# Decoder stack: gated linear attention, convolutional feed-forward, attention with sinks

A Trainium2 kernel in Tile, and a series of changes to it. Each change is traced through the code, then its result is given.

The kernel projects normalised input with three split `F32R` matmuls per K-tile, and a job list, `ORDER`, walks four groups of heads through key, query, value, solve, level and scan jobs. Gated head rows go to `yd` in DRAM or stay in `gated`, are split into `yh` and `yl`, and are multiplied by `a_w_out` into the residual rows `hT`, which `h_pairs` names again in pairs. The feed-forward down projection uses `seven_products`, a seven-multiplication block scheme written as a generator with three steps. SBUF rows and PSUM banks are tagged tiles with fixed slot counts (`ROWS`, `PAIRS`, `BANKS`), and Tile derives the waits from the reads and writes of each tile. Weights pass through two `stage` slots, with `st3` as a third for the down projection, and are cast to a high and a low part.

## The inputs

The reference program's inputs, by name, type and shape:

~~~text
x: float32 [1, 512, 1024]
a_norm_w: float32 [1, 1024]
a_w_in: float32 [1, 1024, 6176]
a_conv_w: float32 [1, 4, 4096]
a_a_log: float32 [1, 16]
a_dt_bias: float32 [1, 16]
a_out_norm_w: float32 [1, 128]
a_w_out: float32 [1, 2048, 1024]
kv_norm_w: float32 [1024]
w_kv: float32 [1024, 512]
b_norm_w: float32 [1, 1024]
b_w_q: float32 [1, 1024, 1024]
b_sinks: float32 [1, 16]
b_w_o: float32 [1, 1024, 1024]
rel_bias_table: float32 [32, 16]
ffn_norm_w: float32 [2, 1024]
ffn_w_up: float32 [2, 1024, 5632]
ffn_conv_w: float32 [2, 3, 5632]
ffn_conv_b: float32 [2, 5632]
ffn_w_down: float32 [2, 2816, 1024]
final_norm_w: float32 [1024]
~~~

## The kernel

This version passes the check below. Parts that the changes do not touch are left out, as marked.

~~~python
from contextlib import ExitStack
import concourse.bass as bass
import concourse.tile as tile
from concourse import mybir
from concourse.masks import make_identity
from concourse._compat import with_exitstack
F32 = mybir.dt.float32
F32R = mybir.dt.float32r
BF16 = mybir.dt.bfloat16
AF = mybir.ActivationFunctionType
ALU = mybir.AluOpType
AX = mybir.AxisListType
PSUM = bass.MemoryType.PSUM
DRAM = bass.MemoryType.DRAM
P = 128
T = 512
NC = T // P
D = 1024
KD = D // P
EPS = 1e-6
NEG = -1e30
HQK = 8
HV = 16
DFF = 2816
NF = DFF // P
ORDER = [
    "K01 B0 P00 P01 I00 I01@-1 V00 I02@-1 I03 Q00 Q01 A00@-3 T01 V01 A01 R0@1 T00 V02 V03 L00@5 L01@8",
    "C00@-6 C01@5 C02@-5 C03 K10@-3 K11 B1 P10 P11@-1 I10 N0@-10 I11@8 I12@5 Q10 I13@3 Q11 R1@2 z z z",
    "z V12 A11 T10 T11@3 A10 V10 V11 z V13 L10 L11@1 g@3 g C10 C11 g@-2 C12 C13 K20 K21 B2 P20 P21",
    "I20@-8 N1@-10 g@2 I21 I22 Q20 I23@2 Q21 z R2 A21 z z T20 A20 V20 V21 V22 V23 g T21 L20 L21 g g g",
    "C20 C21 C22 C23@-3 z K30 K31@5 B3 N2@-6 P30@-8 P31 I30 I31 I32 z@-1 I33 Q30 Q31 R3 A31@8 z@-1 z",
    "A30 T30 V30 V31 V32 T31@5 V33 g L31 g L30 g@-5 g C30@8 C31 C32 C33@8 N3@3 z g@2 z z g@2 g z g",
]
SHIFT = {"R": 7, "B": -31, "g": -44, "K": -1, "N": 8, "C": -2, "P": -3, "I": -1, "A": 1, "L": -4, "T": -4}
@with_exitstack
def kernel_body(
    ctx: ExitStack,
    tc: tile.TileContext,
    x,
    a_norm_w,
    a_w_in,
    a_conv_w,
    a_a_log,
    a_dt_bias,
    a_out_norm_w,
    a_w_out,
    kv_norm_w,
    w_kv,
# ... lines 49 to 61 left out
):
    nc = tc.nc
    V, S, G, PE, SP = nc.vector, nc.scalar, nc.gpsimd, nc.tensor, nc.sync
    cp = ctx.enter_context(tc.tile_pool(name="const", bufs=1))
    cp.tile([P, 40], F32, name="gap_x")
    dp = ctx.enter_context(tc.tile_pool(name="scratch", bufs=1, space=DRAM))
    cnt = [0]
    def nm(s):
        cnt[0] += 1
        return f"{s}_{cnt[0]}"
    wpool = ctx.enter_context(tc.tile_pool(name="weights", bufs=1, side="right"))
    psum = ctx.enter_context(tc.tile_pool(name="ps", bufs=1, space=PSUM))
    BANKS = {"d": 3, "g": 2, "s": 2, "p": 1}
    main = ctx.enter_context(tc.tile_pool(name="main", bufs=1))
    PAIRS = {"sy": 4, "nt": 2, "kT": 2, "qT": 2, "at": 2, "ktok": 2, "vt": 2, "pz": 2, "m32": 1}
    ROWS = {
        "xh": 8,
        "xl": 8,
        "acc": 2,
        "sz": 2,
        "va": 2,
        "dt": 4,
        "ol": 1,
        "zl": 1,
# ... lines 86 to 93 left out
    def row(tag, dt=F32, n=T):
        return main.tile([P, n], dt, tag=tag, bufs=ROWS[tag], name=nm(tag))
    def pair(tag, dt=F32):
        return main.tile([P, 2, T], dt, tag=tag, bufs=PAIRS[tag], name=nm(tag))
    def bank(tag):
        return psum.tile([P, T], F32, tag=tag, bufs=BANKS[tag], name=nm(tag))
    def const(shape, dt=F32, s="c"):
        return cp.tile(list(shape), dt, name=nm(s))
    def load_stage(w, r0, kt, c0):
        st = wpool.tile([P, 8, 256], F32, tag="stage", bufs=2, name=nm("stage"))
        SP.dma_start(st[:, :kt, :], tiles_of(w, r0, kt, c0))
        return st
    def tiles_of(w, r0, kt, c0):
        return w[r0 : r0 + kt * P, c0 : c0 + 256].rearrange("(k p) c -> p k c", p=P)
    def cast(st, kt, half, m=P):
        hi = wpool.tile([P, 8, P], F32R, tag="whi", bufs=3, name=nm("whi"))
        lo = wpool.tile([P, 8, P], F32R, tag="wlo", bufs=3, name=nm("wlo"))
        src = st[:, :kt, half * P : half * P + m]
        S.copy(hi[:, :kt, :m], src)
        V.tensor_tensor(lo[:, :kt, :m], src, hi[:, :kt, :m].bitcast(F32), op=ALU.subtract)
        return hi, lo
    def load_rows(w, tags):
        rows = [row(t)[:].rearrange("p (k c) -> p k c", k=2) for t in tags]
        for i, r in enumerate(rows):
            SP.dma_start(r, tiles_of(w, 2 * i * P, 2, 0))
        return rows
    def cast_rows(rows, half):
        w = weights()
        for i, r in enumerate(rows):
            cast_to(w, 2 * i, r[:, :, half * P : half * P + P])
        return w
    def weights():
        return [wpool.tile([P, 8, P], F32R, tag=t, bufs=3, name=nm(t)) for t in ("whi", "wlo")]
    def cast_to(w, at, src):
        n = src.shape[1]
        hi, lo = [t[:, at : at + n, :] for t in w]
        S.copy(hi, src)
        V.tensor_tensor(lo, src, hi.bitcast(F32), op=ALU.subtract)
    def mm3(ps, w, kt, xh, xl, first=True, last=True, m=P):
        hi, lo = w
        done = []
        for k in range(kt):
            PE.matmul(ps, hi[:, k, :m], xh[k], start=first and k == 0, stop=False)
            PE.matmul(ps, hi[:, k, :m], xl[k][:], start=False, stop=False)
            done.append(PE.matmul(ps, lo[:, k, :m], xh[k], start=False, stop=last and k == kt - 1))
        return done
    def split(src, hi, lo):
        S.copy(hi[:], src)
        V.tensor_tensor(lo[:], src, hi[:].bitcast(F32), op=ALU.subtract)
    def split_scaled(src, col, hi, lo):
        S.activation(hi[:], src, AF.Identity, scale=col)
        V.scalar_tensor_tensor(lo[:], src, col, hi[:].bitcast(F32), op0=ALU.mult, op1=ALU.subtract)
    def behind(later, earlier):
        info = mybir.DependencyInfo(mybir.DependencyClass.NoSync, mybir.DependencyReason.DATA)
        tc.add_manual_dep(later.ins, earlier.ins.name, info, reason="order of issue")
    def together(makes, *after):
        first = None
        for make in makes:
            if first is None:
                first = make()
                for a in after:
                    behind(first, a)
            else:
                with tc.high_priority(JUMP):
                    behind(make(), first)
    JUMP = 4000000
    def turn_row(ps, src, *after):
        cut = [slice(c * P, (c + 1) * P) for c in range(NC)]
        together([lambda cs=cs: PE.transpose(ps[:, cs], src[:, cs], ident[:]) for cs in cut], *after)
    xs = []
    for c in range(NC):
        xt = main.tile([P, D], F32, tag="sy", bufs=4, name=nm("xt"))
# ... lines 166 to 168 left out
    first = wpool.tile([P, 8, 256], F32, tag="stage", bufs=2, name=nm("stage"))
# ... lines 170 to 183 left out
    S.activation(warm[:], epsc[:], AF.Sqrt)
    def columns(parts, n, s, q=SP, tag="acc", place="g"):
        st = row(tag, n=P)
        r = 0
        for ap in parts:
            k = ap.shape[0]
            q.dma_start(st[r : r + k, :], ap)
            r += k
        ps = bank(place)
        PE.transpose(ps[:, :n], st[:n, :], ident[:n, :n])
        t = const([P, n], s=s)
        V.tensor_copy(t[:], ps[:, :n])
        return t
# ... lines 197 to 208 left out
    NA, NFFN, NKV, NB, CB = 0, 8, 24, 32, 40
    for c in range(NC):
        junk = main.tile([P, D], F32, tag="nt", bufs=2, name=nm("junk"))
# ... lines 212 to 226 left out
    def conv_silu(ps, t, o):
        acc = row("acc")
        S.activation(acc[:], ps[:], AF.Identity, scale=cw_c[:, 96 + t : 97 + t])
        for d in range(1, 4):
            col = cw_c[:, 32 * (3 - d) + t : 32 * (3 - d) + t + 1]
            V.scalar_tensor_tensor(acc[:, d:], ps[:, : T - d], col, acc[:, d:], op0=ALU.mult, op1=ALU.add)
        S.activation(o, acc[:], AF.Silu)
        return o
    st = [{} for _ in range(4)]
    passes = {}
    def project(c0, i):
        if c0 not in held_stage:
            held_stage[c0] = load_stage(win, 0, 8, c0)
        ps = bank("d")
        passes[c0 + P * i] = mm3(ps[:], cast(held_stage[c0], 8, i), KD, xh, xl)
        return ps
    def key_proj(g, i):
        if i == 0:
            st[g]["k"] = pair("kT")
        conv_silu(project(HQK * P + 256 * g, i), 8 + 2 * g + i, st[g]["k"][:, i, :])
    key_proj(0, 0)
    wpool.tile([P, 120], F32, tag="gap", bufs=1, name="gap_w")
    QKV = 2 * HQK * P + HV * P
    gst = wpool.tile([P, 8, 256], F32, tag="stage", bufs=2, name=nm("gst"))
# ... lines 251 to 263 left out
    R = row("sz")
# ... lines 265 to 315 left out
    def hc(ap):
        return ap.rearrange("p c h -> p h c")
# ... lines 318 to 330 left out
    Xg = main.tile([P, 4, T], F32, tag="Xg", bufs=1, name="Xg")
# ... lines 332 to 341 left out
    nd = dp.tile([4, 4, NC, 4, 32, 32], F32, name="nd")
    td = dp.tile([4, 4, NC, 4, 32, 32], F32, name="td")
    od = dp.tile([4, P, NC, T], F32, name="od")
    zd = dp.tile([HV, P, T], F32, name="zd")
    yd = dp.tile([HV, P, T], F32, name="yd")
# ... lines 347 to 359 left out
    def key_norms(g):
        pr = slice(2 * g, 2 * g + 2)
        st[g]["kk"] = pair("m32")
        for i in range(2):
            kT = st[g]["k"][:, i, :]
            ps = bank("g")
            cut = [slice(c * P, (c + 1) * P) for c in range(NC)]
            together([lambda cs=cs: PE.matmul(ps[:, cs], kT[:, cs], kT[:, cs], start=True, stop=True) for cs in cut])
            S.copy(st[g]["kk"][:, i, :], ps[:])
            diag = row("va")
            d3 = diag[:].rearrange("p (c t) -> p c t", c=NC)
            V.tensor_tensor(
                d3,
                ps[:].rearrange("p (c t) -> p c t", c=NC),
                ident[:].unsqueeze(1).to_broadcast([P, NC, P]),
                op=ALU.mult,
            )
            V.tensor_reduce(sse[:, 0, 2 * g + i, :], d3, axis=AX.X, op=ALU.add)
        V.tensor_scalar(sse[:, 0, pr, :], sse[:, 0, pr, :], EPS, None, op0=ALU.add)
        V.reciprocal(rk2[:, pr, :], sse[:, 0, pr, :])
        S.activation(nk[:, pr, :], sse[:, 0, pr, :], AF.Sqrt)
        for i in range(2):
            hs = slice(4 * g + 2 * i, 4 * g + 2 * i + 2)
            V.tensor_tensor(
                brk[:, hs, :],
                beta_t[:, hs, :],
                rk2[:, 2 * g + i : 2 * g + i + 1, :].to_broadcast([P, 2, NC]),
                op=ALU.mult,
            )
            V.tensor_tensor(kap[:, hs, :], brk[:, hs, :], egd[:, hs, :], op=ALU.mult)
    def key_products(g, i):
        st[g]["nt", i] = pair("nt")
        for j in range(2):
            hh = 2 * i + j
            h = 4 * g + hh
            ps = bank("g")
            PE.matmul(ps[:], skr[:, h : h + 1].to_broadcast([P, P]), gr, start=True, stop=False)
            PE.matmul(
                ps[:].rearrange("p (c t) -> p c t", c=NC),
                identr[:],
                mnegr[:].unsqueeze(1).to_broadcast([P, NC, P]),
                start=False,
                stop=True,
            )
            dt = row("dt")
            for c in range(NC):
                cs = slice(c * P, (c + 1) * P)
                S.activation(dt[:, cs], ps[:, cs], AF.Exp, bias=ngc[:, h, c : c + 1])
            d3 = dt[:].rearrange("p (c t) -> p c t", c=NC)
            V.tensor_tensor(d3, d3, brk[:, h, :].unsqueeze(2).to_broadcast([P, NC, P]), op=ALU.mult)
            nt = st[g]["nt", i][:, j, :]
            V.tensor_tensor(nt, st[g]["kk"][:, i, :], dt[:], op=ALU.mult)
            for b in range(4):
                bs = slice(32 * b, 32 * b + 32)
                SP.dma_start(
                    nd[g, hh, :, b, :, :].rearrange("n s c -> s n c"),
                    nt[bs, :].rearrange("p (n c) -> p n c", n=NC)[:, :, bs],
                )
            st[g]["dt", hh] = dt
    def query_proj(g, i):
        if i == 0:
            st[g]["q"] = pair("qT")
        conv_silu(project(256 * g, i), 2 * g + i, st[g]["q"][:, i, :])
    def query_norms(g):
        for i in range(2):
            ps = bank("g")
            junk = row("va")
            turn_row(ps, st[g]["q"][:, i, :])
            for c in range(NC):
                cs = slice(c * P, (c + 1) * P)
                S.activation(junk[:, cs], ps[:, cs], AF.Square, accum_out=sse[:, 1, 2 * g + i, c : c + 1])
        pr = slice(2 * g, 2 * g + 2)
        V.tensor_scalar(sse[:, 1, pr, :], sse[:, 1, pr, :], EPS, None, op0=ALU.add)
    def query_products(g, i):
        pq = bank("g")
        k, q = st[g]["k"][:, i, :], st[g]["q"][:, i, :]
        cut = [slice(c * P, (c + 1) * P) for c in range(NC)]
        together([lambda cs=cs: PE.matmul(pq[:, cs], k[:, cs], q[:, cs], start=True, stop=True) for cs in cut])
        at = pair("at")
        for j in range(2):
            V.tensor_tensor(at[:, j, :], pq[:], st[g]["dt", 2 * i + j][:], op=ALU.mult)
            st[g]["at", 2 * i + j] = at[:, j, :]
    def key_tokens(g, i):
        ps = bank("g")
        turn_row(ps, st[g]["k"][:, i, :])
        kt = pair("ktok")
        for j in range(2):
            V.tensor_tensor(
                kt[:, j, :].rearrange("p (c t) -> p c t", c=NC),
                ps[:].rearrange("p (c t) -> p c t", c=NC),
                kap[:, 4 * g + 2 * i + j, :].unsqueeze(2).to_broadcast([P, NC, P]),
                op=ALU.mult,
            )
            st[g]["kt", 2 * i + j] = kt[:, j, :]
    def value_proj(g, hh):
        i, j = hh // 2, hh % 2
        v = row("va")
        conv_silu(project(2 * HQK * P + 512 * g + 256 * i, j), 16 + 4 * g + hh, v[:])
        if j == 0:
            st[g]["vt", i] = pair("vt")
        ps = bank("g")
        turn_row(ps, v)
# ... lines 462 to 466 left out
    def solve(g, part):
        if part == 0:
            N = main.tile([64, 32, 32], F32, tag="sy", bufs=4, name=nm("sN"))
            Tm = main.tile([64, 32, 32], F32, tag="sy", bufs=4, name=nm("sT"))
# ... lines 471 to 495 left out
    def levels(g, pr):
        Yt = pair("sy")
        X = Xg[:, 2 * pr : 2 * pr + 2, :]
# ... lines 499 to 602 left out
    def out_norms(g):
# ... lines 604 to 616 left out
        V.reciprocal(f_c[:, hs, :], f_c[:, hs, :])
    def gate_proj(h):
        ps = project(QKV + 256 * (h // 2), h % 2)
        sz = row("sz")
        S.activation(sz[:], ps[:], AF.Silu)
        SP.dma_start(zd[h], sz[:])
    gated = {}
    def gate(h):
        ot = row("ol" if h < 12 else "dt")
        y = row("zl") if h < 12 else row(("va", "va", "us", "p6s")[h - 12])
        o3 = ot[:].rearrange("p (c e) -> p c e", c=NC)
        j = h % 4
        SP.dma_start(o3, od[h // 4, :, :, j * P : (j + 1) * P])
        SP.dma_start(y[:], zd[h])
        for c in range(NC):
            cs = slice(c * P, (c + 1) * P)
            scaled = S.activation(ot[:, cs], ot[:, cs], AF.Copy, scale=f_c[:, h, c : c + 1])
        pt = bank("g")
        turn_row(pt, ot, scaled)
        V.scalar_tensor_tensor(y[:], pt[:], onw_c[:, 8:9], y[:], op0=ALU.mult, op1=ALU.mult)
        if h < 12:
            SP.dma_start(yd[h], y[:])
        else:
            gated[h] = y
    rb = dp.tile([16, 384], F32, name="rb")
    sink = const([P, 16], s="sink")
    nsink = const([P, 16], s="nsink")
    def bias_rows():
        SP.dma_start(sink[:], b_sinks[0:1, :].to_broadcast([P, 16]))
        V.tensor_scalar(nsink[:], sink[:], -1.0, None, op0=ALU.mult)
        oh_t = row("gr")
        SP.dma_start(oh_t[0:32, 0:P], onehot)
        SP.dma_start(oh_t[0:32, P : P + 16], rel_bias_table)
        rp = bank("g")
        PE.matmul(rp[0:16, 0:P], oh_t[0:32, P : P + 16], oh_t[0:32, 0:P], start=True, stop=True)
        rv = row("zl")
        V.memset(rv[0:16, 0:384], NEG)
        V.tensor_copy(rv[0:16, P - 1 : 2 * P - 1], rp[0:16, 0:P])
        SP.dma_start(rb[:], rv[0:16, 0:384])
    JOBS = {
        "K": key_proj,
        "P": key_products,
        "I": solve,
        "Q": query_proj,
        "A": query_products,
        "T": key_tokens,
        "V": value_proj,
        "L": levels,
        "C": scan,
        "B": key_norms,
        "R": query_norms,
        "N": out_norms,
    }
    heads = {"z": 0, "g": 0}
    base = tc.cur_priority
    for pos, word in enumerate(" ".join(ORDER).split(), 1):
        name, _, later = word.partition("@")
        a, n = name[0], [int(d) for d in name[1:]]
        target = base + 1000 * (100 + pos + SHIFT.get(a, 0) + int(later or 0))
        with tc.high_priority(tc.cur_priority - target):
            if a in heads:
                (gate_proj if a == "z" else gate)(heads[a])
                heads[a] += 1
            else:
                JOBS[a](*n)
    for t in turned_gates:
        behind(t, passes[0][4])
    ctx.enter_context(tc.high_priority(tc.cur_priority - base - 1000000))
    ROLES = {
        "xh": ["xh"],
        "xl": ["xl"],
        "hsq": ["acc"],
        "sum": ["ol"],
        "pT": ["acc", "acc", "ol"],
        "u": ["sz", "sz", "zl"],
        "ga": ["dt"],
        "va": ["va"],
        "rstd": ["p6s"],
        "qh": ["rq"],
        "ql": ["S"],
        "Ta": ["o"],
        "Tb": ["rq"],
    }
    YROLE = ["kT", "qT", "nt", "nt", "sy", "sy", "kT", "qT", "sy", "sy", "at", "at", "ktok", "ktok", "vt", "vt"]
    turn = {}
    def nxt(role, tags):
        turn[role] = turn.get(role, -1) + 1
        return tags[turn[role] % len(tags)]
    def r2(role, dt=F32):
        return row(nxt(role, ROLES[role]), dt)
    def wide(role):
        return pair(nxt("wide", YROLE), F32R)
    def third_stage():
        return main.tile([P, 6, 256], F32, tag="st3", bufs=1, name=nm("st3"))
    yh, yl = [], []
    for h2 in range(HV // 2):
        a, b = wide("G"), wide("L")
        for j in range(2):
            if h2 < 6:
                yr = row("acc") if h2 == 0 else r2("u")
                SP.dma_start(yr[:], yd[2 * h2 + j])
            else:
                yr = gated[2 * h2 + j]
            split(yr[:], a[:, j, :], b[:, j, :])
            yh.append(a[:, j, :])
            yl.append(b[:, j, :])
    h4 = main.tile([P, 4, T], F32, tag="Xg", bufs=1, name="h4")
    h22 = [pair("pz") for _ in range(2)]
    hT = [h4[:, m, :] for m in range(4)] + [h22[m // 2][:, m % 2, :] for m in range(4)]
    h_pairs = [h4[:, 0:2, :], h4[:, 2:4, :], h22[0][:], h22[1][:]]
    x6 = third_stage()[:].rearrange("p k c -> p (k c)")
    xrows = [row("f")[:] for _ in range(3)] + [x6[:, T * u : T * u + T] for u in range(3)]
    for xr in xrows:
        G.tensor_copy(xr[:, 0:1], f_c[:, 8, 0:1])
    xrows += [row("f")[:] for _ in range(2)]
    for m in range(KD):
        x3 = xrows[m].rearrange("p (c e) -> p c e", c=NC)
        SP.dma_start(x3, x[0, :, m * P : (m + 1) * P].rearrange("(c p) e -> p c e", p=P))
        pt = bank("g")
        turn_row(pt, xrows[m])
        S.copy(hT[m], pt[:])
    for m2 in range(KD // 2):
        sts = [load_stage(a_w_out[0], 1024 * u, 8, 256 * m2) for u in range(2)]
        for j in range(2):
            m = 2 * m2 + j
            ps = bank("d")
            for u in range(2):
                w = cast(sts[u], 8, j)
                mm3(ps[:], w, 8, yh[8 * u : 8 * u + 8], yl[8 * u : 8 * u + 8], first=u == 0, last=u == 1)
            V.tensor_tensor(hT[m], hT[m], ps[:], op=ALU.add)
    def rstd_cols(h):
        acc = None
        for k in range(KD):
            sq = r2("sum" if acc is None else "hsq")
            S.activation(sq[:], h[k], AF.Square)
            if acc is None:
                acc = sq
            else:
                V.tensor_tensor(acc[:], acc[:], sq[:], op=ALU.add)
        ps = bank("g")
        for c in range(NC):
            PE.matmul(ps[:, c : c + 1], acc[:, c * P : (c + 1) * P], onec, start=True, stop=True)
        rt = const([P, NC], s="rt")
        S.activation(rt[:], ps[:, 0:NC], AF.Sqrt, bias=epsc[:, 0:1], scale=1.0 / D)
        V.reciprocal(rt[:], rt[:])
        return rt
    def rstd_rows(h):
        rt = rstd_cols(h)
        dg = third_stage()[:, 0:2, :].rearrange("p k c -> p (k c)")
        V.tensor_tensor(
            dg[:].rearrange("p (c t) -> p c t", c=NC),
            ident[:].unsqueeze(1).to_broadcast([P, NC, P]),
            rt[:].unsqueeze(2).to_broadcast([P, NC, P]),
            op=ALU.mult,
        )
        ps = bank("g")
        PE.matmul(ps[:], ones[:], dg[:], start=True, stop=True)
        r = r2("rstd")
        S.copy(r[:], ps[:])
        return r
    def normed(h, off):
        xh, xl = [], []
        for k in range(KD):
            a, b = r2("xh", F32R), r2("xl", F32R)
            split_scaled(h[k], norm_c[:, off + k : off + k + 1], a, b)
            xh.append(a)
            xl.append(b)
        return xh, xl
    def ffn(l, h, last=False):
        wup, wdn = ffn_w_up[l], ffn_w_down[l]
        uh, ul = normed(h, NFFN + 8 * l)
        rs = rstd_rows(h)
        def tap(j, t):
            i = j * 2 * NF + t
            return fcw[l][:, i : i + 1] if i < 128 else onw_c[:, 4 * l + i - 128 : 4 * l + i - 127]
        def up(w, t, tag):
            ps = bank("d")
            mm3(ps[:], w, KD, uh, ul)
            u = r2("u")
            V.tensor_tensor(u[:], ps[:], rs[:], op=ALU.mult)
            acc = r2(tag)
            b = CB + 2 * NF * l + t
            S.activation(acc[:], u[:], AF.Identity, bias=norm_c[:, b : b + 1], scale=tap(2, t))
            for d in (1, 2):
                V.scalar_tensor_tensor(
                    acc[:, d:], u[:, : T - d], tap(2 - d, t), acc[:, d:], op0=ALU.mult, op1=ALU.add
                )
            return acc
        for t0, t1 in ((0, 12), (12, NF)):
            plain = last and t1 == NF
            rows = form_rows()
            sevens = []
            for t in range(t0, t1, 2):
                if l == 0 and t == 6:
                    bias_rows()
                sg = load_stage(wup, 0, 8, t * P)
                sv = load_stage(wup, 0, 8, DFF + t * P)
                f = []
                for j in range(2):
                    a = up(cast(sg, 8, j), t + j, "ga")
                    S.activation(a[:], a[:], AF.Silu)
                    b = up(cast(sv, 8, j), NF + t + j, "va")
                    V.tensor_tensor(b[:], a[:], b[:], op=ALU.mult)
                    f.append(b)
                sevens.append(forms(*f, rows, plain))
            n = len(sevens)
            parts = (range(0, 3), range(3, n))
            todo = []
            for m2 in range(KD // 2):
                srcs = [tiles_of(wdn, (t0 + 2 * r[0]) * P, 2 * len(r), 256 * m2) for r in parts]
                sts = [down_stage(src) for src in srcs]
                if not (plain and m2 == KD // 2 - 1):
                    todo.append(seven_products(sts, srcs, parts, sevens, h_pairs[m2], m2 % 2))
                    if m2 == 1:
                        for i in (0, 1, 0, 0, 1, 1):
                            next(todo[i])
                    elif m2 > 1:
                        for _ in range(3):
                            next(todo[m2])
                    continue
                xs2 = [x for f in sevens for x in (f["f0"], f["f1"])]
                def last_mm(ps, ws, ts, u):
                    r = parts[u]
                    for i, k in enumerate(range(2 * r[0], 2 * r[-1] + 2)):
                        (hi, lo), (xhi, xlo) = ws[u], xs2[k]
                        PE.matmul(ps, hi[:, i, :], xhi[:, ts], start=k == 0, stop=False)
                        PE.matmul(ps, hi[:, i, :], xlo[:, ts], start=False, stop=False)
                        PE.matmul(ps, lo[:, i, :], xhi[:, ts], start=False, stop=k == 2 * n - 1)
                ws = [cast(sts[u], 2 * len(parts[u]), 0) for u in range(2)]
                ps = bank("d")
                for u in range(2):
                    last_mm(ps[:], ws, slice(0, T), u)
                V.tensor_tensor(h[KD - 2], h[KD - 2], ps[:], op=ALU.add)
                ws = [cast(sts[u], 2 * len(parts[u]), 1) for u in range(2)]
                final(h, lambda ps, ts, u: last_mm(ps, ws, ts, u))
    HALF = [slice(0, 256), slice(256, 512)]
    def form_rows():
        for _ in range(len(YROLE)):
            w = wide("G")
            yield w[:, 0, :]
            yield w[:, 1, :]
        for tag in ("S", "S", "us", "f", "f", "f", "gr"):
            yield row(tag, F32R)[:]
        w = pair("m32", F32R)
        yield w[:, 0, :]
        yield w[:, 1, :]
        yield row("acc", F32R)[:]
    def forms(f0, f1, rows, plain):
        B11, B12, B21, B22 = f0[:, HALF[0]], f0[:, HALF[1]], f1[:, HALF[0]], f1[:, HALF[1]]
        ta, tb = r2("Ta"), r2("Tb")
        V.tensor_tensor(ta[:, HALF[0]], B12, B11, op=ALU.subtract)
        V.tensor_tensor(ta[:, HALF[1]], B22, ta[:, HALF[0]], op=ALU.subtract)
        V.tensor_tensor(tb[:, HALF[0]], B22, B12, op=ALU.subtract)
        V.tensor_tensor(tb[:, HALF[1]], B21, ta[:, HALF[1]], op=ALU.subtract)
        def parts(src, hi, lo):
            S.copy(hi, src)
            V.tensor_tensor(lo, src, hi.bitcast(F32), op=ALU.subtract)
            return hi, lo
        def halves(names, w):
            return {n: [t[:, HALF[i]] for t in w] for i, n in enumerate(names)}
        w1 = parts(f1[:], next(rows), next(rows))
        out = {"f1": w1, **halves(("B21", "B22"), w1)}
        if plain:
            out["f0"] = parts(f0[:], next(rows), next(rows))
            out.update(halves(("B11",), out["f0"]))
        else:
            r = next(rows)
            out["B11"] = parts(B11, r[:, HALF[0]], r[:, HALF[1]])
        out.update(halves(("T1", "T2"), parts(ta[:], next(rows), next(rows))))
        out.update(halves(("T3", "T4"), parts(tb[:], next(rows), next(rows))))
        return out
    turns = [0]
    def down_stage(src):
        kt = src.shape[1]
        turns[0] += 1
        if turns[0] % 3 == 0:
            st = third_stage()
        else:
            st = wpool.tile([P, 8, 256], F32, tag="stage", bufs=2, name=nm("stage"))
        SP.dma_start(st[:, :kt, :], src)
        return st
    END = 100
    def seven_products(sts, srcs, parts, sevens, hp, odd):
        h11, h12, h21, h22 = [hp[:, i, HALF[u]] for i in range(2) for u in range(2)]
        n = len(sevens)
        def blocks(u):
            e, o = slice(0, 2 * len(parts[u]), 2), slice(1, 2 * len(parts[u]), 2)
            return sts[u][:, e, 0:P], sts[u][:, o, 0:P], sts[u][:, e, P : 2 * P], sts[u][:, o, P : 2 * P]
        def product(ps, w, at, form, u, first=True, step=2):
            for i, k in enumerate(parts[u]):
                hi, lo = sevens[k][form]
                wk = at + step * i
                kw = dict(skip_group_check=not first)
                PE.matmul(ps, w[0][:, wk, :], hi, start=first and k == 0, stop=False, **kw)
                PE.matmul(ps, w[0][:, wk, :], lo, start=False, stop=False, **kw)
                PE.matmul(ps, w[1][:, wk, :], hi, start=False, stop=k == n - 1, **kw)
        def add(dst, ps, later=60):
            with tc.high_priority(-later):
                V.tensor_tensor(dst, dst, ps, op=ALU.add)
        a, b, d, c = [bank(t)[:, 0:256] for t in ("d", "g", "s", "d" if odd else "p")]
        for u in range(2):
            A11, A12, A21, A22 = blocks(u)
            nk, end = len(parts[u]), u == 1
            V.tensor_tensor(A21, A21, A22, op=ALU.add)
            w = cast(sts[u], 2 * nk, 0)
            product(a, w, 0, "B11", u)
            if end:
                add(h11, a)
            product(b, w, 1, "B21", u)
            if end:
                add(h11, b)
            V.tensor_tensor(A11, A21, A11, op=ALU.subtract)
            V.tensor_tensor(A12, A12, A11, op=ALU.subtract)
            w = cast(sts[u], 2 * nk, 1)
            product(d, w, 0, "T1", u)
            if end:
                add(h22, d)
            product(c, w, 1, "T4", u)
            if end:
                add(h21, c)
            yield
        e = bank("p" if odd else "g")[:, 0:256]
        w4 = weights()
        for u in range(2):
            w = cast(sts[u], 2 * len(parts[u]), 0)
            product(a, w, 0, "T2", u, first=False)
            product(d, w, 1, "B22", u, first=False)
            A11, A12, A21, A22 = blocks(u)
            V.tensor_tensor(A22, A22, A11, op=ALU.subtract)
            cast_to(w4, 4 * u, A22)
        add(hp.rearrange("p u (v t) -> p (u v) t", v=2)[:, 1:4, :], a.unsqueeze(1).to_broadcast([P, 3, 256]), END)
        add(h12, d, END)
        for u in range(2):
            product(e, w4, 4 * u, "T3", u, step=1)
        add(hp[:, 1, :].rearrange("p (u t) -> p u t", u=2), e.unsqueeze(1).to_broadcast([P, 2, 256]), END)
        yield
    def final(h, last_down):
        hw, acc = [], None
        for k in range(KD):
            t = r2("xh")
            hw.append(t)
            if k == KD - 1:
                break
            V.tensor_scalar(t[:], h[k], onw_c[:, 9 + k : 10 + k], None, op0=ALU.mult)
            sq = r2("sum" if acc is None else "hsq")
            S.activation(sq[:], h[k], AF.Square)
            if acc is None:
                acc = sq
            else:
                V.tensor_tensor(acc[:], acc[:], sq[:], op=ALU.add)
        def turned(hf, c, tag):
            pt = bank(tag)
            for k in range(4):
                PE.transpose(pt[:, k * P : (k + 1) * P], hw[4 * hf + k][:, c * P : (c + 1) * P], ident[:])
            return pt
        CUTS = [(0, 2), (2, 4)]
        parts = [bank("d") for _ in CUTS]
        S.activation(warm[:], acc[:, 0:1], AF.Sqrt)
        front = [turned(0, c, t) for c, t in enumerate(["s", "s", "p", "g"])]
        h7, w7 = h[KD - 1], hw[KD - 1]
        sq7 = r2("hsq")
        rt = const([P, NC], s="rt")
        ts = [slice(a * P, b * P) for a, b in CUTS]
        def finish(u):
            c0, c1 = CUTS[u]
            cs = slice(c0, c1)
            V.tensor_scalar(w7[:, ts[u]], h7[:, ts[u]], onw_c[:, 16:17], None, op0=ALU.mult)
            S.activation(sq7[:, ts[u]], h7[:, ts[u]], AF.Square)
            back = [turned(1, c, "s" if u and c % 2 else "d") for c in range(c0, c1)]
            ps = bank("g")
            for c in range(c0, c1):
                for x in (acc, sq7):
                    PE.matmul(ps[:, c : c + 1], x[:, c * P : (c + 1) * P], onec, start=x is acc, stop=x is sq7)
            S.activation(rt[:, cs], ps[:, cs], AF.Sqrt, bias=epsc[:, 0:1], scale=1.0 / D)
            V.reciprocal(rt[:, cs], rt[:, cs])
            for c in range(c0, c1):
                for hf, pt in enumerate((front[c], back[c - c0])):
                    y = r2("xl")
                    if hf:
                        S.activation(y[:], pt[:], AF.Copy, scale=rt[:, c : c + 1])
                    else:
                        V.tensor_scalar(y[:], pt[:], rt[:, c : c + 1], None, op0=ALU.mult)
                    SP.dma_start(out[0, c * P : (c + 1) * P, hf * T : (hf + 1) * T], y[:])
        n = len(CUTS)
        for u in range(n):
            ps = parts[u][:, 0 : ts[u].stop - ts[u].start]
            last_down(ps, ts[u], 0)
            if u > 0:
                finish(u - 1)
            last_down(ps, ts[u], 1)
            V.tensor_tensor(h7[:, ts[u]], h7[:, ts[u]], ps, op=ALU.add)
        finish(n - 1)
    Vp = main.tile([P, NC, 256], F32, tag="m32", bufs=1, name="Vp")
    def attention(h):
# ... lines 1011 to 1043 left out
        issued = []
        def one_by_one(ps, w, k, xh, xl, first, last):
            hi, lo = w
            issued.append(PE.matmul(ps, hi[:, k, :], xh, start=first, stop=False))
            yield
            PE.matmul(ps, hi[:, k, :], xl, start=False, stop=False)
            yield
            PE.matmul(ps, lo[:, k, :], xh, start=False, stop=last)
            yield
# ... lines 1053 to 1069 left out
        def scores(u):
# ... lines 1071 to 1074 left out
            sm = cp.tile([P, 12], F32, tag="sm", bufs=4, name=nm("sm"))
# ... lines 1076 to 1114 left out
        def turn_back(u):
            for i in range(2):
                e, kb0, W = heads[u, i]
                pt = bank("g")
                for b in range(2 * W // P):
                    PE.transpose(pt[:, b * P : (b + 1) * P], e[:, b * P : (b + 1) * P], ident[:])
                pT = r2("pT")
                S.copy(pT[:, 0 : 2 * W], pt[:, 0 : 2 * W])
                heads[u, i] = (pT, kb0, W)
        def values(u):
# ... lines 1125 to 1148 left out
            al.append(b)
        def out_tile(m, sts={}):
            if m % 2 == 0:
                sts[m // 2] = load_stage(b_w_o[0], 0, 8, 128 * m)
            return bank("d"), cast(sts[m // 2], 8, m % 2)
        begun = 5
        def early_outputs(opened):
            for m in range(3):
                opened.append(out_tile(m))
                ps, w = opened[m]
                for k in range(begun):
                    yield from one_by_one(ps[:], w, k, ah[k], al[k], k == 0, False)
        def late_outputs(opened, ks):
            for k in ks:
                for ps, w in opened:
                    yield from one_by_one(ps[:], w, k, ah[k], al[k], False, False)
        at, opened = [], []
        def dense():
            for p in range(2, 8):
                yield from query(p)
            yield from early_outputs(opened)
        def take(stream, n):
            for _ in range(n):
                next(stream, None)
# ... lines 1173 to 1210 left out
_INS = [
# ... lines 1212 to 1233 left out
_OUTS = [((1, T, D), "float32")]
_STARTS = list(range(16)) + [16, 19, 21, 24, 27, 31, 35, 40, 46, 52, 59, 67, 77, 87, 99, 113, 128]
def kernel(**inputs):
# ... lines 1237 to 1247 left out
    for name in _INS + ["onehot"]:
        a = onehot if name == "onehot" else _np.ascontiguousarray(inputs[name])
        arrays[f"in_{name}_dram"] = a
        args.append(nc.dram_tensor(f"in_{name}_dram", a.shape, _mybir.dt.from_np(a.dtype), kind="ExternalInput").ap())
    for i, (shape, dtype) in enumerate(_OUTS):
        dt = _mybir.dt.from_np(_np.dtype(dtype))
        args.append(nc.dram_tensor(f"out_{i}_dram", shape, dt, kind="ExternalOutput").ap())
# ... lines 1255 to 1259 left out
~~~

## The check

Each version is built for the chip and then run in the instruction-level simulator with its race detector on. The run must end, and the outputs must be finite and agree with the reference within bounds. A version can fail by a data race (a PSUM bank conflict among them), a semaphore race, a deadlock, NaN or inf, wrong values, a read of memory that it has not written, or a refusal by the build. The simulator fills memory that was never written with NaN and refuses most reads of bytes that still belong to an earlier tile. Tile gives a tile its slot at its first write; tiles of one tag take their slots in the order in which the code first writes them, while other ready work may be reordered; a deadlock over slots is found when the kernel is built.

## Change 1, to the kernel above

~~~diff
--- before.py
+++ after.py
@@ -950,6 +950,55 @@
             product(e, w4, 4 * u, "T3", u, step=1)
         add(hp[:, 1, :].rearrange("p (u t) -> p u t", u=2), e.unsqueeze(1).to_broadcast([P, 2, 256]), END)
         yield
+    def y_forms():
+        tr = [row(t, F32R)[:] for t in ("dt", "dt", "dt", "dt", "va", "va")]
+        w = pair("m32", F32R)
+        tr += [w[:, 0, :], w[:, 1, :]]
+        tr += [row(t, F32R)[:] for t in ("S", "S", "us", "gr", "f", "f", "f", "acc")]
+        sevens = {}
+        for h2 in (6, 7, 0, 1, 2, 3, 4, 5):
+            if h2 < 6:
+                f0, f1 = [r2("u") for _ in range(2)]
+                for j, yr in enumerate((f0, f1)):
+                    SP.dma_start(yr[:], yd[2 * h2 + j])
+            else:
+                f0, f1 = gated[2 * h2], gated[2 * h2 + 1]
+            B11, B12, B21, B22 = f0[:, HALF[0]], f0[:, HALF[1]], f1[:, HALF[0]], f1[:, HALF[1]]
+            ta, tb = r2("Ta"), r2("Tb")
+            T1, T4, T2, T3 = ta[:, HALF[0]], ta[:, HALF[1]], tb[:, HALF[0]], tb[:, HALF[1]]
+            V.tensor_tensor(T1, B12, B11, op=ALU.subtract)
+            V.tensor_tensor(T2, B22, T1, op=ALU.subtract)
+            V.tensor_tensor(T4, B21, T2, op=ALU.subtract)
+            V.tensor_tensor(T3, B22, B12, op=ALU.subtract)
+            out = {}
+            for t, hi, lo, names in (
+                (ta, r2("xh", F32R)[:], r2("xl", F32R)[:], ("T1", "T4")),
+                (tb, tr[2 * len(sevens)], tr[2 * len(sevens) + 1], ("T2", "T3")),
+            ):
+                split(t[:], hi, lo)
+                for n, half in zip(names, HALF):
+                    out[n] = [hi[:, half], lo[:, half]]
+            g = [yh[2 * h2], yl[2 * h2]], [yh[2 * h2 + 1], yl[2 * h2 + 1]]
+            out["B11"] = [t[:, HALF[0]] for t in g[0]]
+            out["B21"], out["B22"] = [[t[:, half] for t in g[1]] for half in HALF]
+            sevens[h2] = out
+        return [sevens[h2] for h2 in range(HV // 2)]
+    sevens = None
+    for m2 in range(KD // 2):
+        srcs = [tiles_of(a_w_out[0], 1024 * u, 8, 256 * m2) for u in range(2)]
+        sts = [load_stage(a_w_out[0], 1024 * u, 8, 256 * m2) for u in range(2)]
+        if m2 == 0:
+            for j in range(2):
+                m = 2 * m2 + j
+                ps = bank("d")
+                for u in range(2):
+                    w = cast(sts[u], 8, j)
+                    mm3(ps[:], w, 8, yh[8 * u : 8 * u + 8], yl[8 * u : 8 * u + 8], first=u == 0, last=u == 1)
+                V.tensor_tensor(hT[m], hT[m], ps[:], op=ALU.add)
+            sevens = y_forms()
+        else:
+            for _ in seven_products(sts, srcs, (range(0, 4), range(4, 8)), sevens, h_pairs[m2], m2 % 2):
+                pass
     def final(h, last_down):
         hw, acc = [], None
         for k in range(KD):
~~~

The change adds `y_forms`, visiting `h2` 6 and 7 first, and a second `a_w_out` loop that uses `seven_products` for `m2` above 0. Two things are to be checked: whether each block of `hT` receives the `a_w_out` product exactly once over the whole kernel, and whether every `tr` tile gets its slot after the `gated` rows in `va` and `us` are read.

The diff has one hunk, which adds lines after `seven_products`. The loop that follows `S.copy(hT[m], pt[:])` stays: `m2` runs 0 to 3 and `j` 0 to 1, so `m` runs 0 to 7, and each pass sums 16 K-tiles into `ps` and ends in `V.tensor_tensor(hT[m], hT[m], ps[:], op=ALU.add)`. All eight blocks then hold x plus the full product. The added loop reads the same `a_w_out[0]`, `yh` and `yl`. At `m2` 0 it adds to `hT[0]` and `hT[1]`; at 1 to 3 `seven_products` adds into `h_pairs[m2]`, the same storage as `hT[2]` to `hT[7]`. Every block ends as x plus twice the product.

The `tr` tiles get their slots. `h2` 6 and 7 come first and split into four `dt` rows, reading `gated[12]` to `gated[15]`. The `va` rows are written at the third visit and the `us` row at the sixth, after those reads. Nothing stalls, and the feed-forward starts from a doubled projection, so the output is finite and wrong.

Verdict: it gives wrong values.

Result: the version gave wrong values.

~~~text
output 0 (1, 512, 1024): relative error 9.000e-01 (under 2e-2 is asked for); farthest at (0, 262, 226): -21.62649154663086 for 17.338579177856445
~~~

## Change 2, to the kernel above

~~~diff
--- before.py
+++ after.py
@@ -735,15 +735,6 @@
         pt = bank("g")
         turn_row(pt, xrows[m])
         S.copy(hT[m], pt[:])
-    for m2 in range(KD // 2):
-        sts = [load_stage(a_w_out[0], 1024 * u, 8, 256 * m2) for u in range(2)]
-        for j in range(2):
-            m = 2 * m2 + j
-            ps = bank("d")
-            for u in range(2):
-                w = cast(sts[u], 8, j)
-                mm3(ps[:], w, 8, yh[8 * u : 8 * u + 8], yl[8 * u : 8 * u + 8], first=u == 0, last=u == 1)
-            V.tensor_tensor(hT[m], hT[m], ps[:], op=ALU.add)
     def rstd_cols(h):
         acc = None
         for k in range(KD):
@@ -950,6 +941,55 @@
             product(e, w4, 4 * u, "T3", u, step=1)
         add(hp[:, 1, :].rearrange("p (u t) -> p u t", u=2), e.unsqueeze(1).to_broadcast([P, 2, 256]), END)
         yield
+    def y_forms():
+        tr = [row(t, F32R)[:] for t in ("dt", "dt", "dt", "dt", "va", "va")]
+        w = pair("m32", F32R)
+        tr += [w[:, 0, :], w[:, 1, :]]
+        tr += [row(t, F32R)[:] for t in ("S", "S", "us", "gr", "f", "f", "f", "acc")]
+        sevens = {}
+        for h2 in (6, 7, 0, 1, 2, 3, 4, 5):
+            if h2 < 6:
+                f0, f1 = [r2("u") for _ in range(2)]
+                for j, yr in enumerate((f0, f1)):
+                    SP.dma_start(yr[:], yd[2 * h2 + j])
+            else:
+                f0, f1 = gated[2 * h2], gated[2 * h2 + 1]
+            B11, B12, B21, B22 = f0[:, HALF[0]], f0[:, HALF[1]], f1[:, HALF[0]], f1[:, HALF[1]]
+            ta, tb = r2("Ta"), r2("Tb")
+            T1, T4, T2, T3 = ta[:, HALF[0]], ta[:, HALF[1]], tb[:, HALF[0]], tb[:, HALF[1]]
+            V.tensor_tensor(T1, B12, B11, op=ALU.subtract)
+            V.tensor_tensor(T2, B22, T1, op=ALU.subtract)
+            V.tensor_tensor(T4, B21, T2, op=ALU.subtract)
+            V.tensor_tensor(T3, B22, B12, op=ALU.subtract)
+            out = {}
+            for t, hi, lo, names in (
+                (ta, r2("xh", F32R)[:], r2("xl", F32R)[:], ("T1", "T4")),
+                (tb, tr[2 * len(sevens)], tr[2 * len(sevens) + 1], ("T2", "T3")),
+            ):
+                split(t[:], hi, lo)
+                for n, half in zip(names, HALF):
+                    out[n] = [hi[:, half], lo[:, half]]
+            g = [yh[2 * h2], yl[2 * h2]], [yh[2 * h2 + 1], yl[2 * h2 + 1]]
+            out["B11"] = [t[:, HALF[0]] for t in g[0]]
+            out["B21"], out["B22"] = [[t[:, half] for t in g[1]] for half in HALF]
+            sevens[h2] = out
+        return [sevens[h2] for h2 in range(HV // 2)]
+    sevens = None
+    for m2 in range(KD // 2):
+        srcs = [tiles_of(a_w_out[0], 1024 * u, 8, 256 * m2) for u in range(2)]
+        sts = [load_stage(a_w_out[0], 1024 * u, 8, 256 * m2) for u in range(2)]
+        if m2 == 0:
+            for j in range(2):
+                m = 2 * m2 + j
+                ps = bank("d")
+                for u in range(2):
+                    w = cast(sts[u], 8, j)
+                    mm3(ps[:], w, 8, yh[8 * u : 8 * u + 8], yl[8 * u : 8 * u + 8], first=u == 0, last=u == 1)
+                V.tensor_tensor(hT[m], hT[m], ps[:], op=ALU.add)
+            sevens = y_forms()
+        else:
+            for _ in seven_products(sts, srcs, (range(0, 4), range(4, 8)), sevens, h_pairs[m2], m2 % 2):
+                pass
     def final(h, last_down):
         hw, acc = [], None
         for k in range(KD):
~~~

The `a_w_out` projection moves below `seven_products` and uses it for `m2` above 0, with operands from `y_forms`, which visits `h2` 6 and 7 first. Two things are to be checked: whether the `gated` rows in `va` and `us` have had their last read before `tr` tiles take those slots, and whether `sevens` is handed to `seven_products` in the row order of `a_w_out`.

`gate` puts `gated[12]` and `gated[13]` in the two `va` slots, `gated[14]` in `us`, `gated[15]` in `p6s`. Their last readers are the four subtractions at `h2` 6 and 7, the first two visits. Those write `ta` and `tb`, and the splits go to `xh`, `xl` and the four `dt` rows `tr[0]` to `tr[3]`; none of these waits for `va` or `us`. `tr[4]` and `tr[5]` in `va` are first written at the third visit, `tr[10]` in `us` at the sixth. `S`, `us`, `gr`, `f` and `acc` are asked for in the numbers that `form_rows` already keeps live together. Each slot is free when needed.

The list is returned over `range(HV // 2)`, so entry k is head pair k whatever the visiting order. `product` takes weight tile 2i or 2i+1 of `sts[u]`, or for `T3` the tile 4u + i of `w4` that is formed from those two, with k = 4u + i; they stand at `a_w_out` tiles 2k and 2k+1. `ta` holds `T1`, `T4` and `tb` holds `T2`, `T3`, each under its name. The old loop is gone, so `m2` 0 fills `hT[0]` and `hT[1]`, and `h_pairs[1]` to `h_pairs[3]` get the other six blocks once.

Verdict: it passes the check.

Result: the version passed the check.

## Change 3, on top of change 2

~~~diff
--- before.py
+++ after.py
@@ -978,7 +978,7 @@
     for m2 in range(KD // 2):
         srcs = [tiles_of(a_w_out[0], 1024 * u, 8, 256 * m2) for u in range(2)]
         sts = [load_stage(a_w_out[0], 1024 * u, 8, 256 * m2) for u in range(2)]
-        if m2 == 0:
+        if m2 < 2:
             for j in range(2):
                 m = 2 * m2 + j
                 ps = bank("d")
@@ -986,7 +986,8 @@
                     w = cast(sts[u], 8, j)
                     mm3(ps[:], w, 8, yh[8 * u : 8 * u + 8], yl[8 * u : 8 * u + 8], first=u == 0, last=u == 1)
                 V.tensor_tensor(hT[m], hT[m], ps[:], op=ALU.add)
-            sevens = y_forms()
+            if m2 == 0:
+                sevens = y_forms()
         else:
             for _ in seven_products(sts, srcs, (range(0, 4), range(4, 8)), sevens, h_pairs[m2], m2 % 2):
                 pass
~~~

The direct `mm3` path of the `a_w_out` loop now covers `m2` 0 and 1, with `y_forms` still called once after the first. Two things are to be checked: whether `yh` and `yl` stay intact through `y_forms` for the `mm3` calls of `m2` 1, and whether `hT` and `h_pairs` together receive each output block exactly once.

`yh` and `yl` are views of 16 `wide` pairs, one per entry of `YROLE`: two each of `kT`, `qT`, `nt`, `at`, `ktok`, `vt` and four of `sy`, every slot of those tags. `y_forms` asks for rows of `dt`, `va`, `S`, `us`, `gr`, `f`, `acc`, `xh`, `xl`, `o`, `rq`, `sz`, `zl` and one `m32` pair. None is in `YROLE`, and it only takes views of `yh` and `yl` for `B11`, `B21` and `B22`. The next `wide("G")` stands in `form_rows`, which `ffn` runs after this loop. The `mm3` calls of `m2` 1 therefore read unchanged rows.

At `m2` 0 and 1 the direct path adds to `hT[0]` through `hT[3]`. At `m2` 2 and 3 `seven_products` adds into `h_pairs[2]` and `h_pairs[3]`, which are `h22[0]` and `h22[1]`, that is `hT[4]` to `hT[7]`. `sevens` is bound at `m2` 0 under `if m2 == 0:` and is not rebound, so both calls receive the eight entries. Four pairs, eight blocks, one addition of the product to each.

Verdict: it passes the check.

Result: the version passed the check.

## Change 4, to the kernel above

~~~diff
--- before.py
+++ after.py
@@ -713,7 +713,7 @@
         a, b = wide("G"), wide("L")
         for j in range(2):
             if h2 < 6:
-                yr = row("acc") if h2 == 0 else r2("u")
+                yr = r2("u")
                 SP.dma_start(yr[:], yd[2 * h2 + j])
             else:
                 yr = gated[2 * h2 + j]
~~~

The first two `yr` rows, for `h2` 0, now come from `r2("u")` in place of `row("acc")`. Two things are to be checked: whether the `sz` and `zl` slots that the `yr` rows from `r2("u")` take are released by the tiles of `gate_proj` and `gate` without a cycle of waits, and whether the shifted `u` rotation leaves later `u` rows and `rv` in `bias_rows` able to get slots.

The rows of `h2` 0 now take both `sz` slots, and the next row takes `zl`. A `sz` tile of `gate_proj` is last read by `SP.dma_start(zd[h], sz[:])`, and a `zl` row of `gate` by `SP.dma_start(yd[h], y[:])`. All 16 gate projections and all gates stand in the job loop above, and tiles of one tag are first written in code order, so a new `yr` gets its slot only after every earlier `sz` or `zl` tile has had its own. No earlier job can wait for a `yr`. A `yr` is freed by `split`, which waits only for its load and for slots that those earlier jobs release. The waits run one way.

The loop now draws 12 rows, four laps of `sz`, `sz`, `zl`, so `up` starts at `sz`. Each `u` row in `up` is read by one `S.activation` and two `V.scalar_tensor_tensor`, all before the next is coded. `bias_rows` runs at `t == 6`, after 12 such rows; the `zl` row before `rv` has had its readers, and `rv` is freed by its store to `rb`. Only the phase of the rotation moves.

Verdict: it passes the check.

Result: the version passed the check.

## Change 5, on top of change 3

~~~diff
--- before.py
+++ after.py
@@ -735,6 +735,15 @@
         pt = bank("g")
         turn_row(pt, xrows[m])
         S.copy(hT[m], pt[:])
+    for m2 in range(KD // 2):
+        sts = [load_stage(a_w_out[0], 1024 * u, 8, 256 * m2) for u in range(2)]
+        for j in range(2):
+            m = 2 * m2 + j
+            ps = bank("d")
+            for u in range(2):
+                w = cast(sts[u], 8, j)
+                mm3(ps[:], w, 8, yh[8 * u : 8 * u + 8], yl[8 * u : 8 * u + 8], first=u == 0, last=u == 1)
+            V.tensor_tensor(hT[m], hT[m], ps[:], op=ALU.add)
     def rstd_cols(h):
         acc = None
         for k in range(KD):
~~~

The direct `mm3` loop over `a_w_out` is put back after `hT` is filled, while the later loop with `y_forms` and `seven_products` stays. Two things are to be checked: whether each block of `hT` has the `a_w_out` product added exactly once across both loops, and whether `yh` and `yl` remain valid for every `mm3` in the two loops.

The version it starts from has one `a_w_out` loop: `m2` 0 and 1 add through `mm3` to `hT[0]` to `hT[3]`, and `m2` 2 and 3 add through `seven_products` to `h_pairs[2]` and `h_pairs[3]`, which are `hT[4]` to `hT[7]`. That is one addition per block. The diff puts a second loop in front, right after `S.copy(hT[m], pt[:])`. It runs `m2` 0 to 3 and `j` 0 to 1 and adds the full 16-tile product to each of the eight `hT[m]`. Neither loop resets `hT`, so each block holds x, plus the product, plus the product again.

The operands stay valid: `yh` and `yl` fill all 16 `YROLE` pairs, the restored loop only reads them, and `y_forms` takes no tile with those tags. The second sum is therefore the same correct product, up to the rounding of the block scheme, and not something that cancels. The feed-forward reads `hT` with twice the projection in the residual, and the output is finite but wrong.

Verdict: it gives wrong values.

Result: the version gave wrong values.

~~~text
output 0 (1, 512, 1024): relative error 9.000e-01 (under 2e-2 is asked for); farthest at (0, 262, 226): -21.626510620117188 for 17.338579177856445
~~~

## Change 6, on top of change 2

~~~diff
--- before.py
+++ after.py
@@ -964,7 +964,7 @@
             out = {}
             for t, hi, lo, names in (
                 (ta, r2("xh", F32R)[:], r2("xl", F32R)[:], ("T1", "T4")),
-                (tb, tr[2 * len(sevens)], tr[2 * len(sevens) + 1], ("T2", "T3")),
+                (tb, tr[2 * h2], tr[2 * h2 + 1], ("T2", "T3")),
             ):
                 split(t[:], hi, lo)
                 for n, half in zip(names, HALF):
~~~

In `y_forms`, the `T2`/`T3` split now indexes `tr` by `h2` in place of the count `len(sevens)`. Two things are to be checked: whether the `f` and `acc` slots that `h2` 6 and 7 now write first are free by then, and whether the `gated` rows in `va` and `us` are read before `h2` 2 and 5 write those slots.

`tr[12]`, `tr[13]` and `tr[14]` are `f` rows and `tr[15]` is the `acc` row, so `h2` 6 writes two `f` rows and `h2` 7 one `f` and one `acc`. The `f` tiles just before are the five in `xrows`; each is loaded, transposed by `turn_row` and never read again, all in the loop above. `form_rows` keeps three `f` rows live together, so three slots exist. `acc` has two slots, and its preceding tiles, the `yr` rows of `h2` 0, end at `split`. These four rows get slots without anything from later visits.

`gated[12]` to `gated[15]` are read by the subtractions of `h2` 6 and 7, the first two visits, which write only `ta` and `tb`. `tr[4]` and `tr[5]` in `va` are first written at `h2` 2, the fifth visit, and `tr[10]` in `us` at `h2` 5, the last. The old holders have had their last read by then. The indices 2·`h2` and 2·`h2`+1 for 0 to 7 name each of the 16 rows once, so no `T2` or `T3` row is overwritten.

Verdict: it passes the check.

Result: the version passed the check.

## Change 7, on top of change 4

This one passes the check and is taken as given; later changes start from it.

~~~diff
--- before.py
+++ after.py
@@ -24,14 +24,13 @@
 DFF = 2816
 NF = DFF // P
 ORDER = [
-    "K01 B0 P00 P01 I00 I01@-1 V00 I02@-1 I03 Q00 Q01 A00@-3 T01 V01 A01 R0@1 T00 V02 V03 L00@5 L01@8",
-    "C00@-6 C01@5 C02@-5 C03 K10@-3 K11 B1 P10 P11@-1 I10 N0@-10 I11@8 I12@5 Q10 I13@3 Q11 R1@2 z z z",
-    "z V12 A11 T10 T11@3 A10 V10 V11 z V13 L10 L11@1 g@3 g C10 C11 g@-2 C12 C13 K20 K21 B2 P20 P21",
-    "I20@-8 N1@-10 g@2 I21 I22 Q20 I23@2 Q21 z R2 A21 z z T20 A20 V20 V21 V22 V23 g T21 L20 L21 g g g",
-    "C20 C21 C22 C23@-3 z K30 K31@5 B3 N2@-6 P30@-8 P31 I30 I31 I32 z@-1 I33 Q30 Q31 R3 A31@8 z@-1 z",
-    "A30 T30 V30 V31 V32 T31@5 V33 g L31 g L30 g@-5 g C30@8 C31 C32 C33@8 N3@3 z g@2 z z g@2 g z g",
+    "K1 B P0 P1 I0 I1 V0 I2 I3 T1 Q0 Q1 A1 A0 V1 R T0 V2 V3 L0 L1 C0 C1 C2 C3",
+    "K0 K1 B n P0 P1 I0 I1 I2 I3 Q0 Q1 R z z z z V2 A1 T0 T1 A0 V0 V1 z V3 L0 L1 g g g C0 C1 C2 C3",
+    "K0 K1 B P0 P1 I0 n I1 I2 g I3 Q0 Q1 z R z z A0 A1 T0 V0 V1 V2 V3 T1 L0 g g g g L1 C0 C1 C2 C3 z",
+    "K0 K1 B n P0 P1 I0 I1 I2 z I3 Q0 Q1 R A1 z z A0 T0 V0 V1 V2 T1 V3 L0 L1 g g g g C0 C1 C2 C3 N",
+    "z g z z z g g g",
 ]
-SHIFT = {"R": 7, "B": -31, "g": -44, "K": -1, "N": 8, "C": -2, "P": -3, "I": -1, "A": 1, "L": -4, "T": -4}
+SHIFT = {"R": 6, "B": -28, "g": -40, "K": -1, "N": 7, "C": -2, "P": -3}
 @with_exitstack
 def kernel_body(
     ctx: ExitStack,
@@ -669,16 +668,20 @@
     }
     heads = {"z": 0, "g": 0}
     base = tc.cur_priority
-    for pos, word in enumerate(" ".join(ORDER).split(), 1):
-        name, _, later = word.partition("@")
-        a, n = name[0], [int(d) for d in name[1:]]
-        target = base + 1000 * (100 + pos + SHIFT.get(a, 0) + int(later or 0))
-        with tc.high_priority(tc.cur_priority - target):
-            if a in heads:
-                (gate_proj if a == "z" else gate)(heads[a])
-                heads[a] += 1
-            else:
-                JOBS[a](*n)
+    pos = 0
+    for i, line in enumerate(ORDER):
+        for word in line.split():
+            a, n = word[0], [int(d) for d in word[1:]]
+            pos += 1
+            target = base + 1000 * (100 + pos + SHIFT.get(a, 0))
+            with tc.high_priority(tc.cur_priority - target):
+                if a in heads:
+                    (gate_proj if a == "z" else gate)(heads[a])
+                    heads[a] += 1
+                elif a.isupper():
+                    JOBS[a](i, *n)
+                else:
+                    JOBS[a.upper()](i - 1, *n)
     for t in turned_gates:
         behind(t, passes[0][4])
     ctx.enter_context(tc.high_priority(tc.cur_priority - base - 1000000))
@@ -828,12 +831,13 @@
                 if not (plain and m2 == KD // 2 - 1):
                     todo.append(seven_products(sts, srcs, parts, sevens, h_pairs[m2], m2 % 2))
                     if m2 == 1:
-                        for i in (0, 1, 0, 0, 1, 1):
-                            next(todo[i])
+                        advance(todo, "0 1 0")
                     elif m2 > 1:
-                        for _ in range(3):
-                            next(todo[m2])
+                        advance(todo, f"{m2 - 2} {m2 - 1} {m2} ")
+                    if m2 == KD // 2 - 1:
+                        advance(todo, f"{m2 - 1} {m2} {m2}")
                     continue
+                advance(todo, f"{m2 - 2} {m2 - 1} {m2 - 1}")
                 xs2 = [x for f in sevens for x in (f["f0"], f["f1"])]
                 def last_mm(ps, ws, ts, u):
                     r = parts[u]
@@ -885,6 +889,9 @@
         out.update(halves(("T1", "T2"), parts(ta[:], next(rows), next(rows))))
         out.update(halves(("T3", "T4"), parts(tb[:], next(rows), next(rows))))
         return out
+    def advance(todo, order):
+        for i in order.split():
+            next(todo[int(i)])
     turns = [0]
     def down_stage(src):
         kt = src.shape[1]
@@ -895,7 +902,6 @@
             st = wpool.tile([P, 8, 256], F32, tag="stage", bufs=2, name=nm("stage"))
         SP.dma_start(st[:, :kt, :], src)
         return st
-    END = 100
     def seven_products(sts, srcs, parts, sevens, hp, odd):
         h11, h12, h21, h22 = [hp[:, i, HALF[u]] for i in range(2) for u in range(2)]
         n = len(sevens)
@@ -910,9 +916,8 @@
                 PE.matmul(ps, w[0][:, wk, :], hi, start=first and k == 0, stop=False, **kw)
                 PE.matmul(ps, w[0][:, wk, :], lo, start=False, stop=False, **kw)
                 PE.matmul(ps, w[1][:, wk, :], hi, start=False, stop=k == n - 1, **kw)
-        def add(dst, ps, later=60):
-            with tc.high_priority(-later):
-                V.tensor_tensor(dst, dst, ps, op=ALU.add)
+        def add(dst, ps):
+            V.tensor_tensor(dst, dst, ps, op=ALU.add)
         a, b, d, c = [bank(t)[:, 0:256] for t in ("d", "g", "s", "d" if odd else "p")]
         for u in range(2):
             A11, A12, A21, A22 = blocks(u)
@@ -934,21 +939,20 @@
             product(c, w, 1, "T4", u)
             if end:
                 add(h21, c)
+            V.tensor_tensor(A22, A22, A11, op=ALU.subtract)
             yield
-        e = bank("p" if odd else "g")[:, 0:256]
+        e = bank("g")[:, 0:256]
         w4 = weights()
         for u in range(2):
             w = cast(sts[u], 2 * len(parts[u]), 0)
             product(a, w, 0, "T2", u, first=False)
             product(d, w, 1, "B22", u, first=False)
-            A11, A12, A21, A22 = blocks(u)
-            V.tensor_tensor(A22, A22, A11, op=ALU.subtract)
-            cast_to(w4, 4 * u, A22)
-        add(hp.rearrange("p u (v t) -> p (u v) t", v=2)[:, 1:4, :], a.unsqueeze(1).to_broadcast([P, 3, 256]), END)
-        add(h12, d, END)
+            cast_to(w4, 4 * u, blocks(u)[3])
+        add(hp.rearrange("p u (v t) -> p (u v) t", v=2)[:, 1:4, :], a.unsqueeze(1).to_broadcast([P, 3, 256]))
+        add(h12, d)
         for u in range(2):
             product(e, w4, 4 * u, "T3", u, step=1)
-        add(hp[:, 1, :].rearrange("p (u t) -> p u t", u=2), e.unsqueeze(1).to_broadcast([P, 2, 256]), END)
+        add(hp[:, 1, :].rearrange("p (u t) -> p u t", u=2), e.unsqueeze(1).to_broadcast([P, 2, 256]))
         yield
     def final(h, last_down):
         hw, acc = [], None
~~~

## Change 8, on top of change 7

~~~diff
--- before.py
+++ after.py
@@ -831,13 +831,12 @@
                 if not (plain and m2 == KD // 2 - 1):
                     todo.append(seven_products(sts, srcs, parts, sevens, h_pairs[m2], m2 % 2))
                     if m2 == 1:
-                        advance(todo, "0 1 0")
+                        for i in (0, 1, 0, 0, 1, 1):
+                            next(todo[i])
                     elif m2 > 1:
-                        advance(todo, f"{m2 - 2} {m2 - 1} {m2} ")
-                    if m2 == KD // 2 - 1:
-                        advance(todo, f"{m2 - 1} {m2} {m2}")
+                        for _ in range(3):
+                            next(todo[m2])
                     continue
-                advance(todo, f"{m2 - 2} {m2 - 1} {m2 - 1}")
                 xs2 = [x for f in sevens for x in (f["f0"], f["f1"])]
                 def last_mm(ps, ws, ts, u):
                     r = parts[u]
~~~

The interleaved `advance` calls in `ffn` are replaced by direct `next` calls that finish each pair or single `seven_products` generator at its own `m2`. Two things are to be checked: whether `g` banks, with `e` always taken from `g`, and `stage` slots are released in time under the new order, and whether every generator in `todo` is advanced through all three yields, also when `plain` is set.

At `m2` 1 the calls are 0, 1, 0, 0, 1, 1. The first steps of generators 0 and 1 put their `b` tiles in the two `g` slots. The second step of generator 0 runs `add(h11, b)`, which frees one, and its third step writes `e` there. Generator 1 likewise frees its `b` before its own `e`. `d` holds two `a` tiles and one `c`, three of three; `s` two of two; `p` one. Stage tile 4 reuses the slot of tile 1, whatever the phase of `turns`, and is first read in the second step of generator 1, after generator 0 has read its stages for the last time. Generators 2 and 3 then run alone, after the slots they need have been read out.

A generator has three `yield` points: two in the first loop over `u`, one at the end. Indices 0 and 1 each occur three times in the tuple, and `for _ in range(3)` does the same for `m2` 2 and 3. With `plain`, no generator is made at `m2` 3; 0 to 2 are complete, and the tail uses its own stages. Every product is added once.

Verdict: it passes the check.

Result: the version passed the check.
